# A change to a kernel

A Trainium2 kernel in raw Bass. Each change is traced through the code before it is run; then its result is given, and at the end why.

## The inputs

From the reference program:

~~~python
D_MODEL = 1024
BATCH = 1
SEQ = 512
DEPTH = 2
GRID_W = 64
CTX_LEN = 256
NORM_EPS = 1e-6
HEAD_DIM = D_MODEL // 16
GLA_HEADS = 4
GLA_DV = HEAD_DIM
GLA_DK = HEAD_DIM // 2
GLA_GATE_RANK = 16
GLA_TAU = 16.0
GLA_CHUNK = 64
NAT_HEADS = 4
NAT_DH = HEAD_DIM
NAT_WIN_R = 8
NAT_WIN_C = 16
DIFF_HEADS = 4
DIFF_DH = HEAD_DIM
Q_BLOCK = 128
ROPE_BASE = 10000.0
PEER_HEADS = 8
PEER_NKEYS = 128
PEER_EXPERTS = PEER_NKEYS * PEER_NKEYS
PEER_QDIM = 128
PEER_HALF = PEER_QDIM // 2
PEER_TOPK = 16
PEER_TOKEN_BLOCK = 128
GLA_WIDTH = GLA_HEADS * GLA_DV
NAT_WIDTH = NAT_HEADS * NAT_DH
DIFF_WIDTH = DIFF_HEADS * 2 * DIFF_DH
MIX_WIDTH = GLA_WIDTH + NAT_WIDTH + DIFF_WIDTH
PROJ_SIZES = (GLA_HEADS * GLA_DK, GLA_HEADS * GLA_DK, GLA_WIDTH, GLA_WIDTH, GLA_GATE_RANK, GLA_GATE_RANK,
              NAT_WIDTH, NAT_WIDTH, NAT_WIDTH, DIFF_WIDTH, DIFF_WIDTH, DIFF_WIDTH)
PROJ_WIDTH = sum(PROJ_SIZES)
kernel_name = "hybrid_gla_natten_diffattn_peer_dit"
def setup_inputs(seed: int = 0) -> dict:
    key = jax.random.key(seed)
    ks = jax.random.split(key, 21)
    D = D_MODEL
    def nrm(k, shape, s):
        return jax.random.normal(k, shape, jnp.float32) * s
    return {
        "x": nrm(ks[0], (BATCH, SEQ, D), 1.0),
        "c": nrm(ks[1], (BATCH, D), 1.0),
        "ctx": nrm(ks[2], (BATCH, CTX_LEN, D), 1.0),
        "c_ctx": nrm(ks[3], (D,), 1.0),
        "ada_w": nrm(ks[4], (DEPTH, D, 6 * D), 0.5 * D ** -0.5),
        "ada_b": nrm(ks[5], (DEPTH, 6 * D), 0.01),
        "norm1_g": 1.0 + nrm(ks[6], (DEPTH, D), 0.02),
        "norm2_g": 1.0 + nrm(ks[7], (DEPTH, D), 0.02),
        "w_in": nrm(ks[8], (DEPTH, D, PROJ_WIDTH), D ** -0.5),
        "gla_gate_up": nrm(ks[9], (DEPTH, 2, GLA_GATE_RANK, GLA_HEADS * GLA_DK), GLA_GATE_RANK ** -0.5),
        "gla_gate_b": 1.0 + nrm(ks[10], (DEPTH, 2, GLA_HEADS * GLA_DK), 0.1),
        "gla_norm_g": 1.0 + nrm(ks[11], (DEPTH, GLA_WIDTH), 0.02),
        "nat_rpb": nrm(ks[12], (DEPTH, NAT_HEADS, 2 * NAT_WIN_R - 1, 2 * NAT_WIN_C - 1), 0.1),
        "diff_lambda": nrm(ks[13], (DEPTH, 4, DIFF_DH), 0.1),
        "diff_norm_g": 1.0 + nrm(ks[14], (DEPTH, DIFF_WIDTH), 0.02),
        "w_out": nrm(ks[15], (DEPTH, MIX_WIDTH, D), MIX_WIDTH ** -0.5),
        "peer_wq": nrm(ks[16], (DEPTH, D, PEER_HEADS * PEER_QDIM), D ** -0.5),
        "peer_subkeys": nrm(ks[17], (DEPTH, 2, PEER_NKEYS, PEER_HALF), PEER_HALF ** -0.5),
        "peer_u": nrm(ks[18], (DEPTH, PEER_EXPERTS, D), D ** -0.5),
        "peer_v": nrm(ks[19], (DEPTH, PEER_EXPERTS, D), PEER_HEADS ** -0.5),
        "final_g": 1.0 + nrm(ks[20], (D,), 0.02),
    }
def setup_inputs(seed=0):
    import zlib
    import numpy as np
    out = dict(_drawn_inputs(seed))
    spreads = {}
    factors = {'ada_b': 3.184,
     'norm1_g': 5.821,
     'norm2_g': 15.387,
     'gla_gate_b': 5.074,
     'gla_norm_g': 8.0,
     'nat_rpb': 8.0,
     'diff_lambda': 5.866,
     'diff_norm_g': 37.867,
     'final_g': 8.747}
    for name, (base, spread) in spreads.items():
        noise = np.random.default_rng([zlib.crc32(name.encode()), seed]).standard_normal(out[name].shape)
        drawn = base * np.exp(spread * noise) if base else spread * noise
        out[name] = jnp.asarray(drawn.astype(out[name].dtype))
    for name, factor in factors.items():
        out[name] = (out[name] * factor).astype(out[name].dtype)
    return out
~~~

## The kernel

This version passes the check below. Parts that the changes do not touch are left out, as marked.

~~~python
from contextlib import ExitStack
from math import exp as _exp
import numpy as np
import concourse.bass as bass
from concourse import mybir
ALU = mybir.AluOpType
ACT = mybir.ActivationFunctionType
F32 = mybir.dt.float32
U8 = mybir.dt.uint8
U32 = mybir.dt.uint32
AX_X = mybir.AxisListType.X
P = 128
D = 1024
KD = D // P
DEPTH = 2
HIDDEN = 4
SEQ, CTX = 512, 256
CT, LT = CTX // P, SEQ // P
NT = CT + LT
TOK = NT * P
GRID_W = 64
EPS = 1e-6
GQ, GK, GV, GR, GG = 0, 128, 256, 512, 768
# ... lines 24 to 26 left out
HEADS = 4
# ... lines 28 to 32 left out
PH, TOPK, NKEYS = 8, 16, 128
SLOTS = PH * TOPK
# ... lines 35 to 37 left out
RING = 8
# ... lines 39 to 66 left out
class Stage:
    def __init__(self, nc, name):
        self.nc, self.name, self.sems, self.gathers, self.stack = nc, name, [], [], ExitStack()
# ... lines 70 to 73 left out
    def sb(self, name, shape, dt=F32):
        return self.stack.enter_context(self.nc.sbuf_tensor(f"{self.name}_{name}", shape, dt))
    def ps(self, name, shape):
        return self.stack.enter_context(self.nc.psum_tensor(f"{self.name}_{name}", shape, F32))
# ... lines 78 to 107 left out
        self.eng, self.sem, self.count = eng, sem, 0
# ... lines 109 to 124 left out
        mm = nc.tensor.matmul(acc[32 * strip:32 * strip + 2], m.silu[:, :, k], w[:, 512 * strip:512 * strip + 512],
                              start=k == 0, stop=k == KD - 1)
# ... lines 127 to 140 left out
        spread = st.ps("spread", [P, 4, 512])
# ... lines 142 to 145 left out
        acc = st.ps("acc", [P, 512])
        tr = st.ps("tr", [P, 512])
# ... lines 148 to 231 left out
def norm_modulate(nc, m, l, gain, which, t0, t1, HT, st, block, ht, rows_of, H=None, after=None, ready=False):
# ... lines 233 to 236 left out
    tr = st.ps("htr", [P, 2, 2, 512])
# ... lines 238 to 302 left out
    def _(pe):
        for i, t in enumerate(tiles):
# ... lines 305 to 308 left out
            for k in range(KD):
                mm = nc.tensor.transpose(tr[:, i % 2, k // 4, (k % 4) * P:(k % 4 + 1) * P],
# ... lines 311 to 314 left out
def project(nc, m, l, HT, PR, w, scratch):
    last = l == DEPTH - 1
    first = l == 0
    WR, BANKS, AR = PROJ_RING, 3, 2
# ... lines 319 to 322 left out
    with Stage(nc, f"proj{l}") as st:
        acc = st.ps("acc", [P, BANKS, 512])
# ... lines 325 to 337 left out
        with nc.Block() as block:
            def product(pe, i):
# ... lines 340 to 351 left out
                for k in range(KD):
                    mm = nc.tensor.matmul(acc[:, i % BANKS, 0:wd], HT[:, k, t * P:(t + 1) * P], w[:, c % WR, k, 0:wd],
# ... lines 354 to 441 left out
def build(nc, a, out, stop=None, keep=None):
# ... lines 443 to 450 left out
    with ExitStack() as ctx:
        def sb(name, shape, dt=F32):
            return ctx.enter_context(nc.sbuf_tensor(name, shape, dt))
# ... lines 454 to 462 left out
        m.ident = m.small[:, 0:P]
# ... lines 464 to 466 left out
        m.ug = [ctx.enter_context(nc.semaphore(f"u_rows{i}")) for i in range(RING)]
        m.vg = [ctx.enter_context(nc.semaphore(f"v_rows{i}")) for i in range(RING)]
# ... lines 469 to 473 left out
def layer(nc, m, l, stop, out):
    t0 = CT if l == DEPTH - 1 else 0
    with nc.sbuf_tensor(f"Y{l}", [P, NT, D], F32) as Y:
        with nc.sbuf_tensor(f"PR{l}", [P, NT, PROJ], F32) as PR:
            with nc.sbuf_tensor(f"HT{l}", [P, KD, TOK], F32) as HT, nc.sbuf_tensor(f"W{l}", [P, PROJ_RING, KD, 512], F32) as w:
# ... lines 479 to 500 left out
def gla(nc, m, l, PR, Y):
    t0 = CT if l == DEPTH - 1 else 0
    n_out = NT - t0
    orders = [[0, 1, 2, 3, 4, 5], [1, 0, 5, 4, 3, 2]]
    with ExitStack() as ctx:
        def sb(name, shape):
            return ctx.enter_context(nc.sbuf_tensor(f"gla{l}_{name}", shape, F32))
        QT, KT = sb("QT", [P, TOK]), sb("KT", [P, TOK])
        B = sb("B", [P, 2, NT, P + 1])
        QW = sb("QW", [P, 2, TOK])
        S = sb("S", [P, 2, NT, 256])
        gla_gates(nc, m, l, PR, QT, KT, B, QW, S, orders)
        gla_scores(nc, m, l, t0, PR, Y, QT, KT, B, QW, S, orders)
def gla_gates(nc, m, l, PR, QT, KT, B, QW, S, orders):
    with Stage(nc, f"gates{l}") as st:
# ... lines 516 to 520 left out
        U = st.sb("U", [P, 2, 256])
        tr = st.ps("tr", [P, 2, 512])
        Z = st.ps("Z", [P, 2, 1024])
        acc = st.ps("acc", [P, 2, 512])
# ... lines 525 to 530 left out
        with nc.Block() as block:
# ... lines 532 to 536 left out
            def _(pe):
                pe.wait_ge(small, 32)
                nc.tensor.transpose(acc[:, 0, 0:2], brow[:], m.small[0:2, 0:2]).then_inc(btr, 1)
                for t in range(NT):
# ... lines 541 to 546 left out
                    for d in range(2):
                        mm = nc.tensor.transpose(tr[0:16, t % 2, (2 + d) * P:(3 + d) * P],
# ... lines 549 to 554 left out
                def turn(i):
# ... lines 556 to 641 left out
def gla_scores(nc, m, l, t0, PR, Y, QT, KT, B, QW, S, orders):
    tiles = [(d, t) for d in range(2) for t in range(t0, NT)]
    n_dir = NT - t0
    BANKS = 6
    OPERANDS_AT, EVACUATE_AT = 1, 3
    with Stage(nc, f"glascore{l}") as st:
# ... lines 648 to 651 left out
        A = st.sb("A", [P, 2, HEADS, P])
        levels = A[:].rearrange("p b h i -> p (b h) i")
        sc = st.ps("sc", [P, BANKS, 512])
        O = st.ps("O", [P, 2, 512])
# ... lines 656 to 659 left out
        with nc.Block() as block:
# ... lines 661 to 707 left out
            def _(pe):
                def output(n):
# ... lines 710 to 715 left out
                    for h in range(HEADS):
                        mm = nc.tensor.matmul(O[:, n % 2, 64 * h:64 * h + 64], A[:, n % 2, h], PR[:, t, GV + 64 * h:GV + 64 * h + 64],
# ... lines 718 to 736 left out
            def _(dve):
# ... lines 738 to 769 left out
                for n, (d, t) in enumerate(tiles):
# ... lines 771 to 774 left out
                    for lv in range(NLEV):
                        k = n * NLEV + lv
                        dve.wait_ge(scs, k + 1)
                        into = A[:, n % 2].rearrange("p h i -> p (h i)")
                        if lv < NLEV - 1:
                            s = LEVELS[lv]
                            into = level_half(into, s, 1 - d).rearrange("p (h n) s -> p h n s", h=HEADS)
                            mask = bcast(level_half(masks[:, d, lv], s, 1 - d), 1, HEADS)
                            src = sc[:, k % BANKS, 0:256].rearrange("p (h n s) -> p h n s", h=HEADS, s=s)
                        else:
                            into = A[:, n % 2]
# ... lines 786 to 802 left out
def attention(nc, m, l, PR, Y, kind):
# ... lines 804 to 811 left out
    units = [(t, h) for t in range(tq, NT) for h in range(HEADS)]
# ... lines 813 to 816 left out
    with Stage(nc, f"{kind}{l}") as st:
        QT, KT = st.sb("QT", [P, CQ, 2, TOK]), st.sb("KT", [P, CQ, TOK])
        E = st.sb("E", [P, 2, maps, TOK])
        AT = st.sb("AT", [P, 2, TOK])
        stat = st.sb("stat", [P, 3, 16])
        S = st.ps("S", [P, 2, 1024])
        tr = st.ps("tr", [P, 2, 512])
        O = st.ps("O", [P, 2, 512])
        names = ("prep", "evq", "evk", "scores", "negs", "exps", "sums", "chain", "probs", "trs", "eva", "evb", "outs",
                 "oev")
        prep, evq, evk, scores, negs, exps, sums, chain, probs, trs, eva, evb, outs, oev = (st.sem(x) for x in names)
# ... lines 828 to 847 left out
        with nc.Block() as block:
# ... lines 849 to 882 left out
            def _(pe):
                for t in range(NT):
# ... lines 885 to 887 left out
                    for c in range(CQ):
                        mm = nc.tensor.transpose(S[:, t % 2, 512 + c * P:512 + (c + 1) * P], PR[:, t, k0 + c * P:k0 + (c + 1) * P], m.ident)
                    for c in range(CQ if t >= tq else 0):
                        mm = nc.tensor.transpose(S[:, t % 2, c * P:(c + 1) * P], PR[:, t, q0 + c * P:q0 + (c + 1) * P], m.ident)
# ... lines 892 to 895 left out
                def score(u):
                    t, h = units[u]
                    for j in range(maps):
# ... lines 899 to 903 left out
                        for a, b in ((0, 512), (512, TOK)) if wide[u] else ((0, CTX),):
                            mm = nc.tensor.matmul(S[:, g % 2, a:b], q, KT[:, c, a:b], start=True, stop=True)
                        mm.then_inc(scores, 1)
                def output(u):
# ... lines 908 to 914 left out
                    for c in range(nk):
                        mm = nc.tensor.matmul(O[:, u % 2, 0:dv], AT[:, u % 2, c * P:(c + 1) * P],
# ... lines 917 to 919 left out
                for u, (t, h) in enumerate(units):
# ... lines 921 to 927 left out
                    for c in range(keys[u] // P):
                        mm = nc.tensor.transpose(tr[:, c // 4, (c % 4) * P:(c % 4 + 1) * P], E[:, u % 2, 0, c * P:(c + 1) * P], m.ident)
# ... lines 930 to 995 left out
            def _(dve):
# ... lines 997 to 1048 left out
                done = None if diff else Chain(dve, g_chain)
                def gla_output(step):
# ... lines 1051 to 1058 left out
                    elif step == 3:
                        dve.wait_ge(g_gains, 16)
                        done(nc.vector.tensor_tensor(o, o, bcast(g_gain[:], 1, n_out), ALU.mult))
                    elif step == 4:
                        dve.wait_ge(g_silus, 1)
                        done(nc.vector.tensor_tensor(o, o, g_silu[:, tq:NT], ALU.mult))
                    elif step == 5:
                        dve.wait_ge(g_root, 1)
                        done(nc.vector.reciprocal(g_stat[:, 3, 0:n], g_stat[:, 2, 0:n]))
# ... lines 1068 to 1073 left out
                for u in range(N):
# ... lines 1075 to 1080 left out
                    if wide[u]:
# ... lines 1082 to 1084 left out
                        nc.vector.tensor_copy(AT[:, u % 2, 512:TOK], tr[:, 1, 0:256]).then_inc(evb, 1)
                    if not diff and u >= 2:
                        final(u - 2)
                    if not diff and u in G_STEPS:
                        gla_output(G_STEPS.index(u))
                if not diff:
# ... lines 1091 to 1100 stand in the diff
            rows = slice(64 * half, 64 * half + 64)
            mm = nc.tensor.matmul(key_place(ps, n, half), queries[rows, h],
                                  s.sub[rows], start=True, stop=True)
    mm.then_inc(sems.keyed, 1)
def search(nc, dve, link, s, sems, ps, n):
    h = n % PH
    dve.wait_ge(sems.keyed, n // 2 + 1)
    val, idx = s.val[:, :, h], s.idx[:, :, h]
    score = [key_place(ps, n, half) for half in range(2)]
    for half in range(2):
# ... lines 1111 to 1114 left out
    for half in range(2):
        nc.vector.max_index(idx[:, half, 0:8], val[:, half, 0:8], score[half])
        ins = nc.vector.match_replace(s.rest[:, half], val[:, half, 0:8], score[half], NEG)
    ins.then_inc(sems.searched, 1)
    yield
    dve.wait_ge(sems.searched, n + 1)
    for half in range(2):
# ... lines 1122 to 1125 left out
    for half in range(2):
# ... lines 1127 to 1146 left out
def select(nc, dve, link, s, sems, l, j, place):
    largest = s.top[:, :, 0:1]
    nc.vector.tensor_tensor(s.soft[:].rearrange("p (h k) -> p h k", k=TOPK), s.top[:], stretch(largest, TOPK),
                            ALU.subtract).then_inc(sems.shifted, 1)
# ... lines 1151 to 1159 left out
    for a in range(0, PH, HH):
        heads = slice(a * TOPK, (a + HH) * TOPK)
        for half in range(2):
# ... lines 1163 to 1181 left out
        nc.vector.tensor_copy(s.expert[:, place, heads], s.chosen[:, place, heads]).then_inc(sems.chosen, 1)
    dve.wait_ge(sems.soft, j + 1)
# ... lines 1184 to 1187 left out
    at = link.mark(nc.vector.reciprocal(s.sums[:, 1], s.sums[:, 0]))
    yield
    link.hold(at)
    nc.vector.tensor_tensor(s.gate[:, place].rearrange("p (h k) -> p h k", k=TOPK), soft,
                            stretch(s.sums[:, 1].rearrange("p (h o) -> p h o", o=1), TOPK), ALU.mult).then_inc(sems.gated, 1)
def retrieve(nc, dve, link, s, sems, ps, l, j, place):
    for h in range(PH):
        yield from search(nc, dve, link, s, sems, ps, PH * j + h)
    yield from select(nc, dve, link, s, sems, l, j, place)
def softmax_exp(nc, act, s, sems, j):
    act.wait_ge(sems.shifted, j + 1)
    nc.scalar.activation(s.soft[:], s.soft[:], ACT.Exp).then_inc(sems.soft, 1)
def search_sems(st):
    sems = Model()
    sems.queries, sems.keyed, sems.searched, sems.shifted, sems.soft, sems.chosen, sems.gated, sems.chain = (
        st.sem(x) for x in ("queries", "keyed", "searched", "shifted", "soft", "chosen", "gated", "chain"))
    return sems
def experts(nc, m, l, t0, Y, out):
    tiles = list(range(NT - HIDDEN, NT)) + list(range(CT, NT - HIDDEN)) + list(range(t0, CT))
    T = len(tiles)
    n_heads = T * HEADS
    rstat = m.rstat
    GROUPS, GROUP = 32, 4
    RGROUPS = RING // GROUP
    u_rows, v_rows = (m.a[n].rearrange("l e d -> (l e) d") for n in ("peer_u", "peer_v"))
    more = l + 1 < DEPTH
    CW = 256
    CHUNKS = 6 * D // CW
# ... lines 1216 to 1228 stand in the diff
        s = Model()
        s.U, s.V = st.sb("U", [P, RING, D]), st.sb("V", [P, RING, D])
        w_out, wq = s.U, s.V
        s.H = Y
        s.QT = st.sb("QT", [P, NT, PH, P])
        rows = s.QT[:, 1:NT].rearrange("p t h n -> p t (h n)")
# ... lines 1235 to 1237 left out
        HT = lent[:].rearrange("p (k n) -> p k n", n=TOK)
        s.spread, s.part_out = lent[:, 0:P * 32], lent[:, P * 32:P * 32 + D]
        s.G = st.sb("G", [P, 2, D])
        gate_row = s.G
# ... lines 1242 to 1244 left out
        half_out = st.sb("half", [P, 2, 512])
        gain, s.sub = st.sb("gain", [P, 512]), st.sb("sub", [P, NKEYS])
# ... lines 1247 to 1249 left out
        s.rest, s.cand = st.sb("rest", [P, 2, NKEYS]), st.sb("cand", [P, 256])
        sub_rows = s.cand[:, 0:NKEYS].rearrange("n (s d) -> n s d", s=2)
        s.idxf, s.part, s.partf = st.sb("idxf", [P, 2, PH, TOPK]), st.sb("part", [P, 2, SLOTS], U32), st.sb("partf", [P, 2, SLOTS])
        s.hot, s.sel = st.sb("hot", [P, SLOTS // 2, TOPK]), st.sb("sel", [P, 3, SLOTS])
        s.soft, s.sums = st.sb("soft", [P, SLOTS]), st.sb("sums", [P, 2, PH])
        s.chosen, s.expert, s.gate = st.sb("chosen", [P, 2, SLOTS]), st.sb("expert", [P, 2, SLOTS], U32), st.sb("gate", [P, 2, SLOTS])
        s.turned = st.sb("turned", [P, 2, P], U32)
        s.dots, s.gelu, s.w = st.sb("dots", [P, 2, SLOTS]), st.sb("gelu", [P, SLOTS]), st.sb("w", [P, SLOTS])
        s.iota = m.iota
        acc = st.ps("acc", [P, 2, 2, 512])
        ps = st.ps("keys", [P, 2, 512])
        tr = st.ps("tr", [P, 512])
        mod = st.ps("mod", [P, 512])
        out_acc, turn = acc[:, 0], acc[:, 1]
        sems = search_sems(st)
        ug, vg = m.ug, m.vg
# ... lines 1266 to 1271 left out
        squared, mean, root, hs, qprods, qev, subbed = (st.sem(x) for x in (
            "squared", "mean", "root", "h", "qprods", "qev", "subbed"))
        dots, gelus, weights, sums, scaled, zeroed, gates = (st.sem(x) for x in (
            "dots", "gelus", "weights", "vsums", "scaled", "zeroed", "gates"))
# ... lines 1276 to 1279 left out
        etr, wtr, turned, spread = (st.sem(x) for x in ("etr", "wtr", "turned", "spread"))
# ... lines 1281 to 1293 left out
        next_HT = Y[:, NT - HIDDEN:NT].rearrange("p t d -> p (t d)").rearrange("p (k n) -> p k n", k=KD)
        next_out = half_out[:].rearrange("p a (b n) -> p (a b) n", b=2)
        WIDTHS = [240] * 12 + [PROJ - 12 * 240]
        ROWS_AT = 4 * (T - 1)
        units = [(c, i) for c in range(2) for i in range(HIDDEN - 1)] + [(c, HIDDEN - 1) for c in range(2)]
        units += [(c, i) for c in range(2, len(WIDTHS)) for i in range(HIDDEN)]
# ... lines 1300 to 1309 stand in the diff
        def turned_into(kind, i):
            return turn_out[:, i % 2] if kind == "y" else HT[:, :, tiles[i] * P:(tiles[i] + 1) * P]
        def query_banks(i):
# ... lines 1313 to 1355 stand in the diff
            @block.sync
            def _(sp):
                sp.dma_start(gain[:], row_bcast(m.a["diff_norm_g"][l])).then_inc(gains, 16)
                sp.dma_start(sub_rows, m.a["peer_subkeys"][l].rearrange("s n d -> n s d")).then_inc(key_in, 16)
                for half, sem in ((0, w_in), (1, w_in2)):
# ... lines 1361 to 1373 left out
                for stream in streams:
                    sp.dma_start(s.G[:, stream], row_bcast(mod_row(m, l, stream, 5))).then_inc(gates, 16)
                if not more:
                    sp.wait_ge(qprods, 2 * T)
# ... lines 1378 to 1382 left out
                if more:
                    sp.wait_ge(prods, 2 * T)
                    w, b = m.ada_w[l + 1].rearrange("(k p) n -> p k n", p=P), m.ada_b[l + 1:l + 2]
                    for i in range(CHUNKS):
# ... lines 1387 to 1389 left out
                        if i % 2 == 0:
                            if i:
                                sp.wait_ge(stored, 16 * (i // 2))
                            if i == ROWS_AT:
                                sp.wait_ge(sems.searched, PH * T)
# ... lines 1395 to 1402 left out
                    sp.wait_ge(stored, 16 * (CHUNKS // 2))
                sp.wait_ge(gates, 16 * len(streams))
            @block.scalar
            def _(act):
# ... lines 1407 to 1435 left out
                softmax_exp(nc, act, s, sems, 0)
# ... lines 1437 to 1449 left out
                def next_norm(i):
# ... lines 1451 to 1453 left out
                    for half in range(2):
                        nc.scalar.activation(next_HT[:, 4 * half:4 * half + 4, i * P:(i + 1) * P],
                                             ps[:, half].rearrange("p (k n) -> p k n", n=P), ACT.Copy).then_inc(next_ht, 1)
                def next_unit(u):
                    c, i = units[u]
# ... lines 1459 to 1461 left out
                    else:
                        act.wait_ge(next_sq, HIDDEN)
                    nc.scalar.activation(next_out[:, u % 4, 0:WIDTHS[c]], ps[:, u % 2, 0:WIDTHS[c]], ACT.Copy).then_inc(next_ev, 1)
# ... lines 1465 to 1470 left out
                nc.scalar.activation(s.spread, stretch(zero, P * 32), ACT.Copy).then_inc(zeroed, 1)
                for j in range(T + 1):
                    if j:
                        act.wait_ge(dots, SLOTS * j)
                        if j > 1:
                            act.wait_ge(weights, j - 1)
                        nc.scalar.activation(s.gelu[:], s.dots[:, (j - 1) % 2], ACT.Gelu_apprx_tanh).then_inc(gelus, 1)
                        act.wait_ge(wtr, j)
                        act.wait_ge(zeroed, 1)
                        act.wait_ge(sums, GROUPS * (j - 1))
                        for c in range(GROUP):
                            into = bass.AP(s.spread.tensor, s.spread.offset + c * 32 * 32, [[KD * TOK, P], [33, 32]])
                            ins = nc.scalar.activation(into, tr[:, P + 32 * c:P + 32 * c + 32], ACT.Copy)
                        ins.then_inc(spread, 1)
                    for i in [j - 2] if 2 <= j < T else [T - 2, T - 1] if j == T else []:
                        if not more:
# ... lines 1487 to 1493 stand in the diff
                        load_chunk(0)
                        load_chunk(1)
                        for i in range(HIDDEN - 1):
                            next_square(i)
                        next_norm(0)
                        next_norm(1)
                        next_square(HIDDEN - 1)
                        for i in range(2, HIDDEN - 1):
                            next_norm(i)
                        for u in range(BEFORE):
                            if u == EARLY_UNITS:
                                next_norm(HIDDEN - 1)
                            next_unit(u)
                    if more and j == T:
                        for u in range(BEFORE, len(units)):
                            next_unit(u)
                        for b in range(4):
                            act.wait_ge(next_stored[b], 16 * ((len(units) - b + 3) // 4))
            @block.tensor
            def _(pe):
                def transposes(kind, i):
# ... lines 1515 to 1520 left out
                    for k in range(KD):
                        if kind == "y" and k == KD // 2:
                            pe.wait_ge(normed, i + 1)
                        mm = nc.tensor.transpose(turn[:, k // 4, (k % 4) * P:(k % 4 + 1) * P],
                                                 Y[:, tiles[i], k * P:(k + 1) * P], m.ident)
                    mm.then_inc(turns, 1)
                def project_out(i, half):
# ... lines 1528 to 1534 left out
                    for k in range(KD):
                        mm = nc.tensor.matmul(out_acc[:, half], turn_out[:, i % 2, k], w_out[:, k, half * 512:(half + 1) * 512],
                                              start=k == 0, stop=k == KD - 1)
                    mm.then_inc(prods, 1)
                def queries(i, banks=(0, 1)):
# ... lines 1540 to 1544 left out
                    for b, bank in enumerate(query_banks(i)):
# ... lines 1546 to 1551 left out
                        for c in range(4):
                            h = 4 * b + c
                            for k in range(KD):
                                mm = nc.tensor.matmul(bank[:, c * P:(c + 1) * P], wq[:, k, h * P:(h + 1) * P],
                                                      HT[:, k, tiles[i] * P:(tiles[i] + 1) * P], start=k == 0, stop=k == KD - 1)
                        mm.then_inc(qprods, 1)
                def scores(i, step):
                    if step % 2 == 0:
                        pe.wait_ge(qev, 2 * i + 1 + step // 2)
                    key_scores(nc, pe, s, sems, ps, 4 * i + step, s.QT[:, i])
                transposes("y", 0)
                pe.wait_ge(key_in, 16)
                nc.tensor.transpose(ps[:, 0, 0:NKEYS], s.cand[:, 0:NKEYS], m.ident).then_inc(ytrs, 1)
# ... lines 1565 to 1592 left out
                def next_turn(i):
                    pe.wait_ge(next_hs, i + 1)
                    if i == 0:
                        pe.wait_ge(sems.searched, PH * T)
                    elif i < HIDDEN - 1:
                        pe.wait_ge(next_ht, 2 * i)
                    else:
                        pe.wait_ge(next_ev, EARLY_UNITS)
                    for k in range(KD):
                        mm = nc.tensor.transpose(ps[:, k // 4, (k % 4) * P:(k % 4 + 1) * P], next_h[:, k * P:(k + 1) * P], m.ident)
                    mm.then_inc(next_turns, 1)
                def next_product(u):
                    c, i = units[u]
                    if u == 0:
                        pe.wait_ge(next_ht, 2 * (HIDDEN - 1))
                    elif u == EARLY_UNITS:
                        pe.wait_ge(next_ht, 2 * HIDDEN)
                    if i == 0:
                        pe.wait_ge(next_win[c % 2], 16 * (c // 2 + 1))
                    if u >= 2:
                        pe.wait_ge(next_ev, u - 1)
                    for k in range(KD):
# ... lines 1615 to 1627 stand in the diff
                            pe.wait_ge(added, i // 2)
                        for k in range(KD):
# ... lines 1630 to 1670 stand in the diff
                def norm_heads(i):
                    t = tiles[i]
                    for h in range(HEADS):
                        o = Y[:, t, 512 + h * 128:640 + h * 128]
                        u = (t - t0) * HEADS + h
                        ins = nc.vector.scalar_tensor_tensor(out=o, in0=o, scalar=rstat[:, 3, u:u + 1],
                                                             in1=gain[:, h * 128:(h + 1) * 128], op0=ALU.mult, op1=ALU.mult)
                    ins.then_inc(normed, 1)
                def evacuate(kind, i):
                    dve.wait_ge(turns, place[kind, i] + 1)
                    nc.vector.tensor_copy(turned_into(kind, i)[:, 4:8], turn[:, 1].rearrange("p (k n) -> p k n", n=P)).then_inc(ev1, 1)
# ... lines 1682 to 1690 left out
                def normalise(i):
                    t = tiles[i]
                    x = norm_streams.index(0 if t < CT else 1)
# ... lines 1694 to 1701 left out
                finding = retrieve(nc, dve, link, s, sems, ps, l, 0, 0)
# ... lines 1703 to 1744 left out
                def add_out(j):
                    dve.wait_ge(sums, GROUPS * (j + 1))
# ... lines 1747 to 1751 left out
                    nc.vector.tensor_tensor(s.part_out, acc[:, j % 2].rearrange("p a b -> p (a b)"), s.G[:, stream],
                                            ALU.mult).then_inc(scaled, 1)
                    yield
                    dve.wait_ge(scaled, j + 1)
                    nc.vector.tensor_tensor(m.X[:, tiles[j]], m.X[:, tiles[j]], s.part_out, ALU.add).then_inc(xdone, 1)
                def weigh(j):
                    dve.wait_ge(gelus, j + 1)
                    dve.wait_ge(sems.gated, j + 1)
                    if j:
                        dve.wait_ge(wtr, j)
                    nc.vector.tensor_tensor(s.w[:], s.gate[:, j % 2], s.gelu[:], ALU.mult).then_inc(weights, 1)
                def next_norm(k):
# ... lines 1764 to 1767 left out
                    elif k in MEAN_AT:
                        i = MEAN_AT.index(k)
                        dve.wait_ge(next_sq, i + 1)
                        nc.vector.tensor_scalar(stat[:, 1, i:i + 1], stat[:, 0, i:i + 1], 1.0 / D, EPS, ALU.mult, ALU.add).then_inc(next_mean, 1)
                    elif k in SHIFT_AT:
                        i = SHIFT_AT.index(k)
# ... lines 1774 to 1789 left out
                        link(nc.vector.reciprocal(stat[:, 1, i:i + 1], stat[:, 2, i:i + 1]))
                        dve.wait_ge(final_in, 16)
                        nc.vector.scalar_tensor_tensor(out=Y[:, tiles[i]], in0=m.X[:, tiles[i]], scalar=stat[:, 1, i:i + 1], in1=final_g,
                                                       op0=ALU.mult, op1=ALU.mult).then_inc(next_hs, 1)
                for j in range(T):
                    finding = retrieve(nc, dve, link, s, sems, ps, l, j + 1, (j + 1) % 2) if j + 1 < T else iter(())
# ... lines 1796 to 1813 stand in the diff
                        if not more and j >= 2 and k in CLOSE_AT:
                            close(j - 2, CLOSE_AT.index(k))
                        if more and k in MOD_ADD:
                            i = 2 * j + MOD_ADD.index(k)
# ... lines 1818 to 1823 stand in the diff
                        pass
                    if not more:
                        close(j, 0)
                        close(j, 1)
def kernel(**inputs):
# ... lines 1829 to 1842 left out
~~~

## The check

Each version is built for the chip and then run in the instruction-level simulator with its race detector on. The run must end, and the outputs must be finite and agree with the reference within bounds. A version can fail by a data race, a semaphore race, a deadlock, NaN or inf, wrong values, a read of memory that it has not written, or a refusal by the build. The simulator fills memory that was never written with NaN and refuses most reads of bytes that still belong to an earlier tile.

## Change 1, to the kernel above

~~~diff
--- before.py
+++ after.py
@@ -1091,10 +1091,10 @@
                     final(N - 2)
                     final(N - 1)
 def key_place(ps, n, half):
-    return ps[:, half, n % 2 * NKEYS:(n % 2 + 1) * NKEYS]
+    return ps[:, half, n % 4 * NKEYS:(n % 4 + 1) * NKEYS]
 def key_scores(nc, pe, s, sems, ps, step, queries):
-    if step:
-        pe.wait_ge(sems.searched, 2 * step)
+    if step >= 2:
+        pe.wait_ge(sems.searched, 2 * step - 2)
     for n in range(2 * step, 2 * step + 2):
         h = n % PH
         for half in range(2):
@@ -1216,13 +1216,15 @@
     MOD_AT, MOD_ADD = [4, 10, 16, 22], [56, 104]
     STEP_AT, SIDE_AT = [0, 4, 8, 12], 8
     QUERIES_AT = [1, 5, 9, 13]
-    EXPERTS_AT, WEIGHTS_AT, WTR_AT = 9, 2, 1
-    LAG = RING
+    EXPERTS_AT, WEIGHTS_AT = 9, 2
     OUT_AT, TURNED_AT = 28, 48
-    AHEAD_AT = [76 + 4 * n for n in range(RING)]
+    AHEAD_AT = {0: [76 + 4 * n for n in range(RING)], 1: [96 + 4 * n for n in range(RING)]}
+    ALONE = 5 * RING
+    LENT = ALONE // (2 * RING)
+    SIDE_STEP, HELD = 6, 4
+    SCORES_AT = {0: 0, 4: 1, 20: 2}
     U_ALL, V_ALL = T * SLOTS, T * SLOTS
-    FIRST_V = SLOTS + LAG
-    TAIL = U_ALL - FIRST_V
+    TAIL = V_ALL - SLOTS + RING
     streams = [0, 1] if t0 < CT else [0]
     norm_streams = [0, 1] if t0 < CT else [1]
     with Stage(nc, f"experts{l}") as st:
@@ -1300,10 +1302,9 @@
         EARLY_UNITS = 2 * (HIDDEN - 1)
         last_unit = {c: max(u for u, x in enumerate(units) if x[0] == c) for c in range(len(WIDTHS))}
         UNITS_AT = [11, 11, 12, 12, 13, 13] + [g for g in range(15, 32) for _ in range(2)]
-        UNITS_AT = [(T - 1) * GROUPS + g for g in UNITS_AT]
-        UNITS_AT += [T * GROUPS + 2 + 2 * n for n in range(len(units) - len(UNITS_AT))]
-        BEFORE = sum(g < T * GROUPS for g in UNITS_AT)
-        TURN_AT = [(T - 1) * GROUPS + g for g in (8, 9, 11, 14)]
+        BEFORE = len(UNITS_AT)
+        TAIL_UNITS_AT = [2 + 2 * n for n in range(len(units) - BEFORE)]
+        TURN_AT = [8, 9, 11, 14]
         MEAN_AT, SHIFT_AT, COEF_AT = [24, 30, 36, 46], [27, 33, 39, 49], 6
         CLOSE_AT = [OUT_AT + 12, OUT_AT + 16]
         final_g, final_in, final_out = next_g, st.sem("finalin"), st.sem("finalout")
@@ -1313,43 +1314,68 @@
             return [tr[:], mod[:]] if i == 0 else [acc[:, 0, 0], acc[:, 0, 1]]
         def token(k):
             return 32 * (k % GROUP) + k // GROUP
+        def u_count(n):
+            return 16 * (n // RING + 1 + (LENT if n >= SLOTS else 0))
+        def in_u_ring(v):
+            return v < ALONE and v // RING % 2 == 1 or v >= TAIL and (v - TAIL) // RING % 2 == 0
         def v_slot(v):
+            b = v % RING
+            if v < ALONE:
+                turn, ring_of = v // (2 * RING) + 1, s.U if in_u_ring(v) else s.V
+                return (ring_of[:, b], ug[b], 16 * (SLOTS // RING + turn)) if in_u_ring(v) else (ring_of[:, b], vg[b], 16 * turn)
             if v < TAIL:
-                return s.V[:, v % RING], vg[v % RING], 16 * (v // RING + 1)
-            q = v - TAIL
-            if q % (2 * RING) < RING:
-                return s.V[:, q % RING], vg[q % RING], 16 * (TAIL // RING + q // (2 * RING) + 1)
-            return s.U[:, q % RING], ug[q % RING], 16 * (U_ALL // RING + q // (2 * RING) + 1)
+                return s.V[:, b], vg[b], 16 * (v // RING - LENT + 1)
+            q = (v - TAIL) // (2 * RING) + 1
+            if in_u_ring(v):
+                return s.U[:, b], ug[b], 16 * (U_ALL // RING + LENT + q)
+            return s.V[:, b], vg[b], 16 * (TAIL // RING - LENT + q)
         with nc.Block() as block:
             @block.gpsimd
             def _(pool):
                 pool.wait_ge(prods, 2 * T)
-                for n in range(FIRST_V + V_ALL):
-                    j, k = n // SLOTS, n % SLOTS
-                    if n < U_ALL:
-                        if k in (0, SLOTS // 2):
-                            pool.wait_ge(sems.chosen, 2 * j + 1 + 2 * k // SLOTS)
-                        if n >= RING:
-                            pool.wait_ge(dots, n - RING + 1)
-                        pool.indirect_dma_start(s.U[:, n % RING], None, u_rows, bass.IndirectOffsetOnAxis(
-                            ap=s.expert[:, j % 2, k:k + 1], axis=0)).then_inc(ug[n % RING], 16)
-                    v = AHEAD_AT.index(n) if n in AHEAD_AT else n - FIRST_V
-                    if v >= RING or n in AHEAD_AT:
-                        i, e = v // SLOTS, token(v % SLOTS)
-                        if v == 0:
-                            pool.wait_ge(qprods, 2 * T)
-                        if v % SLOTS == 0:
-                            pool.wait_ge(turned, i + 1)
-                        if v % GROUP == 0:
-                            if TAIL + RING <= v < TAIL + 2 * RING:
-                                pool.wait_ge(dots, U_ALL - RING + v % RING + GROUP)
-                            elif v >= TAIL + 2 * RING:
-                                pool.wait_ge(sums, v // GROUP - 2 * RGROUPS + 1)
-                            elif v >= RING:
-                                pool.wait_ge(sums, v // GROUP - RGROUPS + 1)
-                        into, done, _ = v_slot(v)
-                        pool.indirect_dma_start(into, None, v_rows, bass.IndirectOffsetOnAxis(
-                            ap=s.turned[:, i % 2, e:e + 1], axis=0)).then_inc(done, 16)
+                def ask_u(j, k):
+                    n = j * SLOTS + k
+                    if k in (0, SLOTS // 2):
+                        pool.wait_ge(sems.chosen, 2 * j + 1 + 2 * k // SLOTS)
+                    if SLOTS <= n < SLOTS + RING:
+                        pool.wait_ge(sums, (ALONE - 2 * RING + k) // GROUP + 1)
+                    elif n >= RING:
+                        pool.wait_ge(dots, n - RING + 1)
+                    pool.indirect_dma_start(s.U[:, n % RING], None, u_rows, bass.IndirectOffsetOnAxis(
+                        ap=s.expert[:, j % 2, k:k + 1], axis=0)).then_inc(ug[n % RING], 16)
+                def ask_v(v):
+                    i, e = v // SLOTS, token(v % SLOTS)
+                    if v == 0:
+                        pool.wait_ge(qprods, 2 * T)
+                    if v % SLOTS == 0:
+                        pool.wait_ge(turned, i + 1)
+                    if v % GROUP == 0:
+                        if RING <= v < 2 * RING:
+                            pool.wait_ge(dots, SLOTS - RING + v % RING + GROUP)
+                        elif TAIL <= v < TAIL + RING:
+                            pool.wait_ge(dots, U_ALL - RING + v % RING + GROUP)
+                        elif 2 * RING <= v < ALONE or v >= TAIL + RING:
+                            pool.wait_ge(sums, v // GROUP - 2 * RGROUPS + 1)
+                        elif v >= ALONE:
+                            pool.wait_ge(sums, v // GROUP - RGROUPS + 1)
+                    into, done, _ = v_slot(v)
+                    pool.indirect_dma_start(into, None, v_rows, bass.IndirectOffsetOnAxis(
+                        ap=s.turned[:, i % 2, e:e + 1], axis=0)).then_inc(done, 16)
+                for j in range(T):
+                    asked = 0 if j == 0 else ALONE if j == 1 else RING
+                    for k in range(SLOTS):
+                        ask_u(j, k)
+                        if j and asked + k < SLOTS:
+                            ask_v((j - 1) * SLOTS + asked + k)
+                        elif j >= 2:
+                            ask_v(j * SLOTS + asked + k - SLOTS)
+                        elif k in AHEAD_AT[j]:
+                            ask_v(j * SLOTS + AHEAD_AT[j].index(k))
+                    if j == 0:
+                        for v in range(RING, ALONE):
+                            ask_v(v)
+                for v in range(TAIL, V_ALL):
+                    ask_v(v)
                 for v in range(V_ALL - 2 * RING, V_ALL):
                     _, done, count = v_slot(v)
                     pool.wait_ge(done, count)
@@ -1487,7 +1513,9 @@
                             next_square(i)
                             act.wait_ge(next_mean, i + 1)
                             nc.scalar.activation(stat[:, 2, i:i + 1], stat[:, 1, i:i + 1], ACT.Sqrt).then_inc(next_root, 1)
-                    if j + 1 < T:
+                    if j == 1:
+                        softmax_exp(nc, act, s, sems, 1)
+                    if 0 < j < T - 1:
                         softmax_exp(nc, act, s, sems, j + 1)
                     if more and j == T - 1:
                         act.wait_ge(sems.searched, PH * T)
@@ -1615,13 +1643,14 @@
                         mm = nc.tensor.matmul(ps[:, u % 2, 0:WIDTHS[c]], next_HT[:, k, i * P:(i + 1) * P],
                                               next_w[:, c % 2, k, 0:WIDTHS[c]], start=k == 0, stop=k == KD - 1)
                     mm.then_inc(next_prods, 1)
-                for G in range((FIRST_V + V_ALL) // GROUP):
-                    j, g = G // GROUPS, G % GROUPS
-                    if j + 1 < T and g in STEP_AT:
+                def beside(j, g):
+                    if j == 0 and g in SCORES_AT:
+                        scores(1, SCORES_AT[g])
+                    if 0 < j < T - 1 and g in STEP_AT:
                         scores(j + 1, STEP_AT.index(g))
                     if j == 0 and g in QUERIES_AT and QUERIES_AT.index(g) + 2 < T:
                         queries(QUERIES_AT.index(g) + 2)
-                    if more and j < CHUNKS // 4 and g in MOD_AT:
+                    if more and g in MOD_AT:
                         i = 4 * j + MOD_AT.index(g)
                         pe.wait_ge(adas, 16 * (i + 1))
                         if i >= 2 and i % 2 == 0:
@@ -1630,41 +1659,57 @@
                             mm = nc.tensor.matmul(mod[0:2, i % 2 * CW:i % 2 * CW + CW], m.silu[:, :, k], s.ada[:, k],
                                                   start=k == 0, stop=k == KD - 1)
                         mm.then_inc(modded, 1)
-                    if 0 < j <= T and g == WTR_AT:
-                        pe.wait_ge(weights, j)
-                        pe.wait_ge(turned, j)
-                        if j > 1:
-                            pe.wait_ge(spread, j - 1)
-                        nc.tensor.transpose(tr[:, P:2 * P], s.w[:], m.ident).then_inc(wtr, 1)
-                    if j < T and g == EXPERTS_AT:
+                    if g == EXPERTS_AT:
                         pe.wait_ge(sems.chosen, 2 * j + 2)
                         if j:
                             pe.wait_ge(spread, j)
                         nc.tensor.transpose(tr[:, 0:P], s.chosen[:, j % 2], m.ident).then_inc(etr, 1)
-                    V = G - FIRST_V // GROUP
-                    if V >= 0:
-                        i, g = V // GROUPS, V % GROUPS
-                        if g == 0:
-                            pe.wait_ge(spread, i + 1)
-                            if i >= 2:
-                                pe.wait_ge(scaled, i - 1)
+                    if more and j == T - 1:
+                        for i in range(HIDDEN):
+                            if TURN_AT[i] == g:
+                                next_turn(i)
+                        for u in range(BEFORE):
+                            if UNITS_AT[u] == g:
+                                next_product(u)
+                def turn_weights(j):
+                    pe.wait_ge(weights, j)
+                    pe.wait_ge(turned, j)
+                    if j > 1:
+                        pe.wait_ge(spread, j - 1)
+                    nc.tensor.transpose(tr[:, P:2 * P], s.w[:], m.ident).then_inc(wtr, 1)
+                def weighted_sum(i, g):
+                    if g == 0:
+                        pe.wait_ge(spread, i + 1)
+                        if i >= 2:
+                            pe.wait_ge(scaled, i - 1)
+                    V = i * GROUPS + g
+                    for c in range(GROUP):
+                        _, done, count = v_slot(V * GROUP + c)
+                        pe.wait_ge(done, count)
+                    for half in range(2):
                         for c in range(GROUP):
-                            _, done, count = v_slot(V * GROUP + c)
-                            pe.wait_ge(done, count)
-                        for half in range(2):
-                            for c in range(GROUP):
-                                e = 32 * c + g
-                                mm = nc.tensor.matmul(acc[32 * c:32 * c + 32, i % 2, half], s.spread[:, e * 32:e * 32 + 32],
-                                                      v_slot(V * GROUP + c)[0][:, 512 * half:512 * half + 512],
-                                                      start=g == 0, stop=g == GROUPS - 1)
-                        mm.then_inc(sums, 1)
-                    if more:
-                        for i in range(HIDDEN):
-                            if TURN_AT[i] == G:
-                                next_turn(i)
-                        for u in range(len(units)):
-                            if UNITS_AT[u] == G:
-                                next_product(u)
+                            e = 32 * c + g
+                            mm = nc.tensor.matmul(acc[32 * c:32 * c + 32, i % 2, half], s.spread[:, e * 32:e * 32 + 32],
+                                                  v_slot(V * GROUP + c)[0][:, 512 * half:512 * half + 512],
+                                                  start=g == 0, stop=g == GROUPS - 1)
+                    mm.then_inc(sums, 1)
+                for g in range(GROUPS):
+                    beside(0, g)
+                for j in range(1, T):
+                    turn_weights(j)
+                    behind = (ALONE if j == 1 else RING) // GROUP
+                    for g in range(GROUPS + behind):
+                        if j == 1 and g == 2:
+                            scores(1, 3)
+                        if g >= behind:
+                            beside(j, g - behind)
+                        if g < GROUPS:
+                            weighted_sum(j - 1, g)
+                turn_weights(T)
+                for g in range(GROUPS):
+                    if more and g in TAIL_UNITS_AT:
+                        next_product(BEFORE + TAIL_UNITS_AT.index(g))
+                    weighted_sum(T - 1, g)
             @block.vector
             def _(dve):
                 link = Chain(dve, sems.chain)
@@ -1796,18 +1841,18 @@
                     adding = add_out(j - 2) if j >= 2 else iter(())
                     for k in range(SLOTS):
                         n = j * SLOTS + k
-                        dve.wait_ge(ug[n % RING], 16 * (n // RING + 1))
+                        dve.wait_ge(ug[n % RING], u_count(n))
                         nc.vector.tensor_tensor_reduce(out=s.U[:, n % RING], in0=s.U[:, n % RING], in1=s.H[:, tiles[j]],
                                                        scale=1.0, scalar=0.0, op0=ALU.mult, op1=ALU.add,
                                                        accum_out=s.dots[:, j % 2, k:k + 1]).then_inc(dots, 1)
-                        if j and k == WEIGHTS_AT:
+                        if j >= 2 and k == WEIGHTS_AT:
                             weigh(j - 1)
                         if k in (OUT_AT, OUT_AT + 2):
                             next(adding, None)
                         elif k == TURNED_AT:
                             dve.wait_ge(etr, j + 1)
                             nc.vector.tensor_copy(s.turned[:, j % 2], tr[:, 0:P]).then_inc(turned, 1)
-                        elif k >= SIDE_AT:
+                        elif k >= SIDE_AT and (j or (k - SIDE_AT) % SIDE_STEP == 0):
                             next(finding, None)
                         if more and j == T - 1:
                             next_norm(k)
@@ -1818,6 +1863,12 @@
                             dve.wait_ge(modded, 2 * (i + 1))
                             dve.wait_ge(rows_in, 32 * (i + 1))
                             nc.vector.tensor_tensor(s.rows[:], s.rows[:], mod[0:2], ALU.add).then_inc(added, 1)
+                    if j == 0:
+                        for _ in range(HELD):
+                            next(finding, None)
+                        weigh(0)
+                        for _ in finding:
+                            pass
                 weigh(T - 1)
                 for j in (T - 2, T - 1):
                     for _ in add_out(j):
~~~

### Trace

1. The diff, hunk by hunk:
   - `key_place` / `key_scores`: column index `n % 4` instead of `n % 2` in PSUM `ps` [P, 2, 512]. The wait becomes `searched >= 2*step - 2`, and only for `step >= 2`.
   - Constants: `ALONE` = 40, `LENT` = 2, `TAIL` = V_ALL - 120, `SIDE_STEP`, `HELD`, `SCORES_AT`, two AHEAD lists.
   - Unit placement: `UNITS_AT`, `TAIL_UNITS_AT`, `TURN_AT` relative to a tile.
   - `u_count`, `in_u_ring`, `v_slot` and the gpsimd loops: rings `s.U`, `s.V`, semaphores `ug`, `vg`, waits on `dots` and `sums`.
   - Scalar: softmax 1 moves to j = 1.
   - Tensor: the flat G loop becomes `beside`, `turn_weights`, `weighted_sum`.
   - Vector: `u_count`, tile 1's search thinned during j = 0, `weigh(0)` moved after the loop.

2. Bytes of `ps`. The largest column is (3+1)*128 = 512, which is one 2 KiB bank of fp32 per half. So n = 0..3 lie side by side in bank `half`, and nothing leaves the tensor.

3. Byte reuse. Step 2 writes n = 4, 5 into the columns of n = 0, 1 and waits `searched >= 2`. `ins.then_inc(sems.searched, 1)` sits on the last `match_replace` that reads `score`, after the printed reads of `score`. Step 3 waits for 4, and so on. No byte is overwritten before its search has finished with it, so byte overlap closes.

4. Bank use. May TensorE write a bank while VectorE reads it? Step s may start with `searched` = 2s-2. `keyed` is then already s, so `dve.wait_ge(sems.keyed, n // 2 + 1)` lets search n = 2s-2 run. That search does `max_index(..., score[half])` and `match_replace(..., score[half], NEG)` on banks 0 and 1. Step s writes both halves, hence both banks, for all the query tokens in the output partitions, hence the same quadrants.
   With real numbers, step 6 writes n = 12, 13 in columns 0..255 of both banks once `searched` = 10. Search 10 reads columns 256..383 of those banks, enabled by `keyed >= 6` from step 5. Only the columns are disjoint. The Trainium skill's PSUM page says a TensorE write and a VectorE read of one bank and quadrant collide even at disjoint columns, and must be guarded by bank.

5. Does another wait order them? In the old code `searched >= 2*step` held step 6 until search 11 had finished, so the banks were quiet. In the new code scores(1, 2) is issued at g = 20 of `beside(0, g)`.
   Earlier PE waits there are `sems.chosen >= 2` at g = 9, the query waits, and ada waits with `added`. `chosen >= 2` belongs to tile 0, whose search ends before search 8. `scores` adds `qev` only on even steps. None of these printed lines follows searches 10 or 11.
   Step 5, at g = 4, waits `searched >= 8`, while search 8 can already run on `keyed >= 5`. Again only columns differ. Step 1 of tile 0 has no `searched` wait at all. Its call site is in lines left out, but steps 5 and 6 are printed.

6. Is the pattern avoided elsewhere? `turn_weights` writes `tr[:, P:2 * P]` and waits `turned`, whose reader takes `tr[:, 0:P]`. The `etr` transpose into `tr[:, 0:P]` waits `spread`, whose reader takes `tr[:, P + 32 * c ...]`. These columns are disjoint, so those waits serve the bank. The change keeps them for `tr` but removes the equivalent for `ps`. The suspicion stands.

7. Ring arithmetic. v = 0..7 use V, 8..15 U, 16..23 V, 24..31 U, 32..39 V. U slots therefore get two extra gathers per semaphore: LENT = 2. `u_count(128)` = 16*(16+1+2) = 304. v = 8 expects 16*(16+1) = 272, and v = 24 expects 288. These agree.
   V count: v = 40 gives 16*(5-2+1) = 64, the fourth use after v = 0, 16, 32. At T = 6, TAIL = 648: v = 648 is in U, expecting 16*(96+2+1), and v = 656 is in V, expecting 16*(81-2+1) = 1280. v = 640 gives 16*(80-2+1) = 1264, so the sequence is consecutive.

8. Overwrite waits on the rings. ask_v(8) waits dots 128-8+0+4 = 124, so U slots 0..3 are consumed, and v = 12 waits 128. ask_v(16) waits sums 4-4+1 = 1, releasing v = 0..3. ask_u(1, 0) waits sums 24//4+1 = 7, releasing v = 24..27 from U. ask_v(40) waits sums 10-2+1 = 9, releasing v = 32..35. In the tail v = 656 waits sums 164-4+1 = 161, releasing v = 640..643, the previous V users. All close.

9. Deadlock around tile 1. During j = 0 the finder is resumed at k = 8, 14, ..., 122, which is 20 times and misses 28, 30 and 48. `HELD` makes 24. scores(1, 3) comes only after `turn_weights(1)`, which needs `weigh(0)`. So 24 resumptions must stop before search 14 waits `keyed >= 8`. Some yields of `search` are in lines left out; if a search took four resumptions, 24 would give exactly six searches. The printed lines cannot settle it further.

10. After `weigh(0)`: PE turns weights, ACT spreads, weighted sums g = 0, 1 use v = 0..7 asked ahead, and scores(1, 3) follows. ACT then runs softmax 1 after `spread`, which releases the rest of `finding`. gpsimd has v = 8..39 to issue before tile 1's experts; its greatest sums wait is 9-4+1 = 6, which PE reaches without tile 1's choice. No cycle shows.

11. Tail units. `TAIL_UNITS_AT` starts at 2 and steps by 2; `BEFORE` = 6 + 34 = 40 and `len(units)` = 8 + 11*4 = 52, so 12 positions, 2..24, all below 32. Every unit is issued. `next_turn` on `ps` still waits `searched >= PH*T`, so that reuse is guarded by bank.

12. Weighing. The rings and counts hold, and the deadlock question rests on omitted yields that the constants seem to fit. The fault that the printed code shows is the relaxed `searched` wait: TensorE writes new key scores into both banks of `ps` while VectorE may read the other columns of those banks. It arises in the first key-score steps, before any output. The forecast is a PSUM bank conflict, reported as a data race.

Verdict before the run: it fails with a data race (chance of passing: 23 in 100).

### Result

The version failed with a data race.

~~~text
PsumBankConflict: PSUM bank conflict (core 0): PE WRITE(experts0_keys) and the earlier DVE READ(experts0_keys) both use PSUM bank 4, partitions 0-31, and nothing orders them: the earlier instruction is DVE instruction #721 and engine PE is only synchronized with DVE instructions through #693.
Prior Instruction I-15041 : DVE MatchReplace out=[dt.float32@experts0_rest_set:[[256, 128], [1, 128]]] in=[dt.float32@experts0_val_set+16:[[256, 128], [1, 8]], dt.float32@experts0_keys_set+128:[[1024, 128], [1, 128]]] imm_value=-3e+38 
Current Instruction I-11194 :  PE Matmult out=[dt.float32@experts0_keys_set+256:[[1024, 128], [1, 128]]] in=[dt.float32@experts0_sub_set:[[128, 64], [1, 128]], dt.float32@experts0_QT_set+256:[[6144, 64], [1, 128]]] start_tensor_calc=True stop_tensor_calc=True tile_size=(64, 128) tile_position=(0, 0) 
~~~

## Trying a fix

Steps 4 and 5 found it. The message shows it at tile 0: step 1 writes n=2 at `keys+256`, without a `searched` wait, while search 1's MatchReplace reads `keys+128` in bank 4. Every step needs both banks quiet, hence `searched >= 2 * step`; delayed `SCORES_AT` keeps that wait deadlock-free.

~~~diff
--- before.py
+++ after.py
@@ -1094,6 +1094,6 @@
     return ps[:, half, n % 4 * NKEYS:(n % 4 + 1) * NKEYS]
 def key_scores(nc, pe, s, sems, ps, step, queries):
-    if step >= 2:
-        pe.wait_ge(sems.searched, 2 * step - 2)
+    if step:
+        pe.wait_ge(sems.searched, 2 * step)
     for n in range(2 * step, 2 * step + 2):
         h = n % PH
@@ -1223,5 +1223,5 @@
     LENT = ALONE // (2 * RING)
     SIDE_STEP, HELD = 6, 4
-    SCORES_AT = {0: 0, 4: 1, 20: 2}
+    SCORES_AT = {0: 0, 14: 1, 24: 2}
     U_ALL, V_ALL = T * SLOTS, T * SLOTS
     TAIL = V_ALL - SLOTS + RING
~~~

Each key-score step now follows all earlier searches, so neither bank has a reader. The risk is a deadlock with the thinned search. Placing steps 5 and 6 at g = 14 and 24 lets `etr`, the queries and `modded` be issued before the stricter waits, while `added` at g = 16 still follows step 5. Step 7 needs searches 12 and 13, which step 6 feeds. The left-out yields and any hidden second fault remain the doubt. Chance of passing: 77 in 100.

The patched version deadlocked.

~~~text
DeadlockException: Deadlock detected!
simulate(): machine quiescent with 9 timeline(s) still parked — deadlock:
  Core 0: DVE waits for PL, PL waits for PE, PE waits for DVE.
  Core 0: DVE is stuck at I-16388 (CustomDveAnt, kernel.py:1845): u_rows1 (Sem102) is 544 and must be >= 560. PL I-6332 (DMACopy, kernel.py:1344) would add 16, but comes 3 instructions after I-6327, where PL is stuck; 145 more instructions would add to it.
  Core 0: PL is stuck at I-6327 (RegisterMove, just before kernel.py:1362): experts0_vsums (Sem159) is 32 and must be >= 33. PE I-12264 (Matmult, kernel.py:1692) would add 1, but comes 11 instructions after I-12250, where PE is stuck; 159 more instructions would add to it.
[cut]
~~~

### A second try, on top of the first

The first fault is gone; a deadlock it hid now shows. `u_rows1` at 560 is n = 257, so DVE stands at tile 2, k = 1. The pool has issued `ask_u(2, 0)` and holds in `ask_v(136)`, which needs `sums` 136//4 - 4 + 1 = 33, from `weighted_sum(1, 0)`. PE's place is cut, but DVE is what it waits for: very likely `weights >= 2` in `turn_weights(2)`. `weigh(1)` comes only at k = 2, behind rows 257 and 258. The change's `asked = RING` set this off: v = 136 is asked at k = 0, where the old loop reached it at k = 16. `weigh` must therefore come before any row behind that wait, so at k = 0. All later tiles have the same order and are mended by the one constant; asking V rows later would undo the change.

~~~diff
--- before.py
+++ after.py
@@ -1217,5 +1217,5 @@
     STEP_AT, SIDE_AT = [0, 4, 8, 12], 8
     QUERIES_AT = [1, 5, 9, 13]
-    EXPERTS_AT, WEIGHTS_AT = 9, 2
+    EXPERTS_AT, WEIGHTS_AT = 9, 0
     OUT_AT, TURNED_AT = 28, 48
     AHEAD_AT = {0: [76 + 4 * n for n in range(RING)], 1: [96 + 4 * n for n in range(RING)]}
~~~

Row k = 0 is requested before the blocked `ask_v`, and `weigh(j - 1)` needs only the previous tile's dots, its gates, the gelu and `wtr` at `j - 1`. PE can then turn the weights and reach the first sum with V rows asked ahead. Afterwards the pool at k needs group k // 4, behind `beside(k // 4 - 2)`, which leaves the searches, `etr` and `added` room. Left-out yields and a further hidden fault remain the risk. Chance of passing: 83 in 100.

The patched version passed the check.

The pass confirms both cures together; `SCORES_AT` was not tested alone and rests on left-out yields, and the patched version was not run on a chip. It gives up the one-step lookahead of key scores, so `n % 4` gains no overlap. "asking V rows later would undo the change" is false: `ask_v(136)` behind `ask_u(2, 2)` would also break the cycle and keep the rest. The sum in that try is miswritten too: `RGROUPS` is 2, so the wait of `ask_v(136)` is 136 // 4 - 2 + 1 = 33. PE's place was cut from the message, so its wait for `weights` was inferred from the printed code; the pass after `weigh` alone was moved bears it out.

## Why change 1 failed

The deciding rule is in the Trainium skill's PSUM page: a TensorE write and a VectorE read of one bank and quadrant collide even at disjoint columns, with an error and bad data. Before the change, `searched >= 2 * step` protected these lines. If a chip overlapped the two, the read could return wrong data; this kernel was not run on one.

The second fault follows from queue order: an engine held at a wait issues nothing behind it. A gather's wait may therefore rest only on work that needs no later gather of that queue. In the old loop v = 136 followed the U rows up to k = 16 of tile 2, so `weigh(1)` at k = 2 had its rows.

The trace in hindsight. Step 4 decided the first fault. Step 5 worked it at steps 5 and 6 and mentioned in passing that step 1 "has no `searched` wait at all"; the reported pair is at that step, tile 0.

Step 12 is false where it rests the deadlock question on omitted yields alone: the printed lines close a cycle at tile 2, which steps 9 and 10, confined to tile 1, did not look for. The bank conflict hid it until the second run. It needed the question which U rows gpsimd has asked for when `ask_v` waits for the sum that follows `weigh(j - 1)`.

Steps 1 to 4, 7 and 8 hold. Recounted: 20 resumptions plus `HELD` 4 make 24; TAIL = 648; 40 + 12 = 52 units.

Step 9 rested on a guess of four resumptions per search. The patched version passes with `HELD` unchanged, so its search does not deadlock there, but that does not prove the count of four.

To carry over. When a semaphore wait between a TensorE writer and a VectorE reader of PSUM is loosened because the columns no longer overlap, check whether the places still share a bank and quadrant, beginning with the first step that loses its wait. When gathers are asked for earlier, follow each new wait through the other engines to see whether it needs a gather queued behind it, in every tile and not only the first.
